# A change to a kernel

A Trainium2 kernel in Tile. Each change is traced through the code before it is run; then its result is given, and at the end why.

## The inputs

From the reference program:

~~~python
D_MODEL = 1024
BATCH = 1
SEQ = 512
DEPTH = 2
MEM_LEN = 256
EPS = 1e-6
NEG_INF = -1e30
FORCE_SCORE = 1e4
CONV_CH = 512
CONV_WIDTH = 31
NSA_HEADS = 8
NSA_KV_GROUPS = 2
NSA_HEAD_DIM = 64
CMP_BLOCK = 32
CMP_STRIDE = 16
CMP_HIDDEN = 256
SLC_BLOCK = 64
N_SELECT = 16
WINDOW = 512
NSA_QBLOCK = 64
MLA_HEADS = 4
Q_RANK = 384
KV_RANK = 256
QK_NOPE = 128
QK_ROPE = 64
V_DIM = 128
ROPE_THETA = 10000.0
ATTN_QBLOCK = 128
REL_BUCKETS = 32
REL_MAX_DIST = 128
XATTN_HEADS = 4
XATTN_HEAD_DIM = 128
FFN_HIDDEN = -(-8 * D_MODEL // (3 * 256)) * 256
IN_SIZES = (2 * CONV_CH, NSA_HEADS * NSA_HEAD_DIM, 6 * NSA_KV_GROUPS * NSA_HEAD_DIM, 3 * NSA_HEADS, Q_RANK, KV_RANK, QK_ROPE, 3 * D_MODEL)
IN_COLS = 2 * CONV_CH + NSA_HEADS * NSA_HEAD_DIM + 6 * NSA_KV_GROUPS * NSA_HEAD_DIM + 3 * NSA_HEADS + Q_RANK + KV_RANK + QK_ROPE + 3 * D_MODEL
kernel_name = 'hybrid_conformer_nsa_mla_block'
~~~

The reference program's inputs, by name, type and shape:

~~~text
x: float32 [1, 512, 1024]
mem: float32 [1, 256, 1024]
positions: int32 [1, 512]
rel_bias: float32 [32, 8]
norm_mix: float32 [2, 1024]
norm_xattn: float32 [2, 1024]
norm_mem: float32 [2, 1024]
norm_ffn: float32 [2, 1024]
norm_final: float32 [1024]
w_in: float32 [2, 1024, 6104]
conv_w: float32 [2, 31, 512]
conv_b: float32 [2, 512]
conv_ln_g: float32 [2, 512]
conv_ln_b: float32 [2, 512]
w_branch_conv: float32 [2, 512, 1024]
cmp_pos_k: float32 [2, 32, 64]
cmp_w1_k: float32 [2, 2048, 256]
cmp_b1_k: float32 [2, 256]
cmp_w2_k: float32 [2, 256, 64]
cmp_pos_v: float32 [2, 32, 64]
cmp_w1_v: float32 [2, 2048, 256]
cmp_b1_v: float32 [2, 256]
cmp_w2_v: float32 [2, 256, 64]
w_branch_nsa: float32 [2, 512, 1024]
mla_norm_q: float32 [2, 384]
mla_norm_kv: float32 [2, 256]
w_uq: float32 [2, 384, 768]
w_ukv: float32 [2, 256, 1024]
w_branch_mla: float32 [2, 512, 1024]
w_out: float32 [2, 1024, 1024]
w_xq: float32 [2, 1024, 512]
w_xkv: float32 [2, 1024, 1024]
w_xo: float32 [2, 512, 1024]
w_gate_up: float32 [2, 1024, 5632]
w_down: float32 [2, 2816, 1024]
~~~

## The kernel

This version passes the check below. Parts that the changes do not touch are left out, as marked.

~~~python
import math
from contextlib import ExitStack
import concourse.bass as bass
import concourse.tile as tile
from concourse import mybir
from concourse._compat import with_exitstack
F32 = mybir.dt.float32
F32R = mybir.dt.float32r
I32 = mybir.dt.int32
AF = mybir.ActivationFunctionType
OP = mybir.AluOpType
PSUM = bass.MemoryType.PSUM
DRAM = bass.MemoryType.DRAM
L = 2
T = 512
D = 1024
NT = T // 128
KD = D // 128
MEM = 256
EPS = 1e-6
NEG = -1e30
CH = 512
TAPS = 31
# ... lines 24 to 27 left out
Z_A, Z_B, Z_Q = 0, 512, 1024
Z_KC, Z_VC, Z_KS, Z_VS, Z_KW, Z_VW = 1536, 1664, 1792, 1920, 2048, 2176
Z_G, Z_CQ, Z_CKV, Z_KR = 2304, 2328, 2712, 2968
Z_M = 3032
def pieces(value, bits, n):
    out = []
    for _ in range(n - 1):
# ... lines 35 to 41 left out
def kernel_body(ctx, tc, x, mem, positions, rel_bias, norm_mix, norm_xattn, norm_mem, norm_ffn, norm_final,
# ... lines 43 to 46 left out
                      c_ident, c_flip, c_onehot, c_freq, out, dbg=None):
    nc = tc.nc
    cst = ctx.enter_context(tc.tile_pool(name="cst", bufs=1))
# ... lines 50 to 57 stand in the diff
    def bank(tag, name=None):
        return ps.tile([128, 512], F32, name=name or f"ps_{tag}", tag=tag, bufs=PBUFS[tag])
    def f(ap):
        return ap.bitcast(F32)
    def mm3(o, lh, ll, rh, rl, start, stop):
        nc.tensor.matmul(o, lh, rh, start=start, stop=False)
        nc.tensor.matmul(o, lh, rl, start=False, stop=False)
        nc.tensor.matmul(o, ll, rh, start=False, stop=stop)
    def hilo(hi, lo, src, scale=None):
        if scale is None:
            nc.scalar.copy(hi, src)
            nc.vector.tensor_tensor(lo, src, f(hi), op=OP.subtract)
        else:
            nc.scalar.activation(hi, src, AF.Copy, scale=scale)
            nc.vector.scalar_tensor_tensor(lo, src, scale, f(hi), op0=OP.mult, op1=OP.subtract)
    def load(parts):
        raw = new("raw", (128, 2048))
        for view, src in parts(raw):
            nc.sync.dma_start(view, src)
        return raw
    def unit(src, shape):
        n = math.prod(shape)
        h = new("wh", (128, 1024), F32R)
        l = new("wl", (128, 1024), F32R)
        names = " ".join("abc"[:len(shape)])
        kw = dict(zip("abc", shape))
        hv = h[:, :n].rearrange(f"p ({names}) -> p {names}", **kw) if len(shape) > 1 else h[:, :n]
        lv = l[:, :n].rearrange(f"p ({names}) -> p {names}", **kw) if len(shape) > 1 else l[:, :n]
        hilo(hv, lv, src)
# ... lines 87 to 93 stand in the diff
    def fm_blocks(w, cols, kt):
        per = 2048 // (kt * 128)
        for i in range(0, len(cols), per):
            c = cols[i:i + per]
            n = len(c)
            def parts(raw):
                rv = raw[:, :kt * n * 128].rearrange("p (k c) -> p k c", k=kt)
                j = 0
                while j < n:
                    e = j + 1
                    while e < n and c[e] == c[e - 1] + 128:
                        e += 1
                    yield (rv[:, :, j * 128:e * 128],
                           w[:, c[j]:c[j] + (e - j) * 128].rearrange("(k p) c -> p k c", p=128))
                    j = e
            raw = load(parts)
# ... lines 110 to 115 stand in the diff
            for k in range(kt):
                xh, xl = xs(k)
                mm3(o[:, c0:c1], wh[:, k, :], wl[:, k, :], xh[:, c0:c1], xl[:, c0:c1], k == 0, k == kt - 1)
    ident = cst.tile([128, 128], F32, name="ident")
# ... lines 120 to 122 left out
    mhalf = cst.tile([128, 8], F32, name="mhalf")
# ... lines 124 to 127 left out
    bd = dr.tile([2, 128, 4, 512], F32, name="bd")
# ... lines 129 to 139 left out
    def rstd_of(ss, n):
# ... lines 141 to 143 left out
        else:
            nc.vector.tensor_scalar(r[:, 0:1], ss[:, 0:1], EPS, None, op0=OP.add)
        nc.gpsimd.tensor_tensor(r[:, 1:2], r[:, 0:1], mhalf[:, 0:1], op=OP.pow)
        return r[:, 1:2]
    def norm_rows(halves, g):
# ... lines 149 to 155 stand in the diff
        for i, xh in enumerate(halves):
            nc.vector.scalar_tensor_tensor(hn[i], xh, r, g[:, i * 512:(i + 1) * 512], op0=OP.mult, op1=OP.mult)
        return hn
    def turn(src, n):
        tp = bank("t")
# ... lines 161 to 163 left out
    def norm_to_hT(halves, g, t):
        for i, h in enumerate(norm_rows(halves, g)):
            tp = turn(h, 4).rearrange("p (k c) -> p k c", k=4)
            hilo(hTh[:, 4 * i:4 * i + 4, t * 128:(t + 1) * 128], hTl[:, 4 * i:4 * i + 4, t * 128:(t + 1) * 128], tp)
    def show(name, ap, view=None):
        if dbg is not None and name in dbg:
            dst = dbg[name] if view is None else view(dbg[name])
            nc.gpsimd.dma_start(dst, ap)
# ... lines 172 to 174 left out
    def rotary_tables():
        pi = cst.tile([128, NT], I32, name="pos_i")
        nc.scalar.dma_start(pi, positions.rearrange("o (t p) -> p (o t)", p=128))
        fq = cst.tile([128, 32], F32, name="freq")
# ... lines 179 to 186 stand in the diff
        for e in (17, 6, 0):
            period = 2.0 * math.pi * 2.0 ** e
            nc.vector.tensor_scalar(k, a, 1.0 / period, magic, op0=OP.mult, op1=OP.add)
            nc.vector.tensor_scalar(k, k, magic, None, op0=OP.subtract)
# ... lines 191 to 207 left out
        for c0, c1 in ((0, 512), (512, NBIAS)):
# ... lines 209 to 223 left out
    seen = cst.tile([128, 1], F32, name="seen")
# ... lines 225 to 230 left out
        units = list(units) if tail is None else units
        held = []
# ... lines 233 to 263 left out
    def mix(l, x_src, g_mix, x_now):
        W = w_in[l]
# ... lines 266 to 268 left out
        for i, vec in enumerate((conv_b, conv_ln_g, conv_ln_b)):
            nc.scalar.dma_start(v1[i * 4:i * 4 + 4, 128:256], vec[l].rearrange("(m p) -> m p", p=128))
        for i, vec in enumerate((cmp_pos_k, cmp_pos_v)):
# ... lines 272 to 282 left out
        vT = new("vT", (128, 176))
        nc.vector.tensor_scalar(vT[:, 0:124], tv[:, 0:124], 0.5, None, op0=OP.mult)
        nc.vector.tensor_copy(vT[:, 124:173], tv[:, 124:173])
        cw = vT[:, 0:124].rearrange("p (m j) -> p m j", m=4)
        cb, lg, lb = vT[:, 124:128], vT[:, 128:132], vT[:, 132:136]
# ... lines 288 to 294 stand in the diff
            w = sum(c1 - c0 for c0, c1 in cols)
            for k0 in range(0, KD, 4):
                def parts(raw):
                    rv = raw[:, :4 * w].rearrange("p (k c) -> p k c", k=4)
# ... lines 299 to 303 left out
                rv = load(parts)[:, :4 * w].rearrange("p (k c) -> p k c", k=4)
                for k in range(0, 4, 2):
                    h, lo = unit(rv[:, k:k + 2, :], (2, w))
                    yield [(k0 + k + i, h[:, i, :], lo[:, i, :]) for i in range(2)]
# ... lines 308 to 314 stand in the diff
            nc.vector.tensor_tensor(d4[:, :, 0, :], s4[:, :, 1, :],
                                    nsinT[:, t, None, :].to_broadcast([128, n, 32]), op=OP.mult)
            nc.vector.tensor_tensor(d4[:, :, 1, :], s4[:, :, 0, :],
                                    sinT[:, t, None, :].to_broadcast([128, n, 32]), op=OP.mult)
# ... lines 319 to 331 left out
        tp = bank("t")
        for t in range(NT):
            nc.tensor.transpose(tp[0:64, t * 128:(t + 1) * 128], krot[:, t * 64:(t + 1) * 64], ident)
# ... lines 335 to 343 stand in the diff
            nc.gpsimd.memset(u[:, 0:TAPS - 1], 0.0)
            th = new("ca", name="th")
            nc.scalar.activation(th, p, AF.Tanh, scale=0.5)
            nc.vector.scalar_tensor_tensor(u[:, TAPS - 1:], th, 1.0, pa, op0=OP.add, op1=OP.mult)
            c = new("ca", name="ca")
            us[m] = c
            tc.cur_priority += 100000
            nc.vector.tensor_scalar(c, u[:, 0:T], cw[:, m, 0:1], cb[:, m:m + 1], op0=OP.mult, op1=OP.add)
# ... lines 352 to 359 stand in the diff
        sq = []
# ... lines 361 to 367 stand in the diff
            hilo(lat[i][0], lat[i][1], p, gl[:, i:i + 1])
            if i in (2, 4):
                if i == 2:
                    means = bank("mm")
# ... lines 372 to 376 left out
                sq = []
        cqT, ckvT = lat[:3], lat[3:]
        rst = new("rst", (128, 16))
        nc.vector.tensor_scalar(rst[:, 8:16], means[:, 0:8], EPS, None, op0=OP.add)
# ... lines 381 to 394 stand in the diff
                                 w_ukv[l].rearrange("(k p) c -> p k c", p=128))])
        rv = raw.rearrange("p (k h c) -> p k h c", k=2, h=4)
        wkh = new("wh", (128, 1024), F32R), new("wl", (128, 1024), F32R)
        wvh = new("wh", (128, 1024), F32R), new("wl", (128, 1024), F32R)
        for k in range(2):
            for w, c0 in ((wkh, 0), (wvh, 128)):
                hilo(w[0][:, k * 512:(k + 1) * 512].rearrange("p (h c) -> p h c", h=4),
                     w[1][:, k * 512:(k + 1) * 512].rearrange("p (h c) -> p h c", h=4), rv[:, k, :, c0:c0 + 128])
        for h in range(4):
            p = bank("mm")
            for k in range(2):
# ... lines 406 to 412 stand in the diff
            p = bank("mm")
            s = slice(t * 128, (t + 1) * 128)
# ... lines 415 to 420 left out
        raw = load(lambda raw: [(raw[:, k * 256:(k + 1) * 256].rearrange("p (h c) -> p h c", h=4),
# ... lines 422 to 424 left out
        for t in range(NT):
            p = bank("mm")
            s = slice(t * 128, (t + 1) * 128)
# ... lines 428 to 434 stand in the diff
        qpe = [None] * 4
        for m in range(2):
            tp = bank("mm")
# ... lines 438 to 443 left out
        for h0 in range(0, 4, 2):
            raw = load(lambda raw: [(raw[:, k * 256:(k + 1) * 256].rearrange("p (h c) -> p h c", h=2),
                                     wq[:, k, h0:h0 + 2, 0:128]) for k in range(3)])
            wn = unit(raw[:, 0:768].rearrange("p (k c) -> p k c", k=3), (3, 256))
            for h in range(h0, h0 + 2):
                p = bank("mm")
                c = slice((h - h0) * 128, (h - h0 + 1) * 128)
                for k in range(3):
# ... lines 452 to 465 stand in the diff
                S = bank("s")
                o = S[:, 0:n]
                nc.tensor.matmul(o, qn[h][0][:, q], kn[h][0][:, 0:n], start=True, stop=False)
                nc.tensor.matmul(o, qn[h][0][:, q], kn[h][1][:, 0:n], start=False, stop=False)
# ... lines 470 to 476 stand in the diff
                                               scalar=-NEG, op0=OP.add, op1=OP.min, accum_out=s[:, 0:1])
                nc.scalar.activation(p[:, 0:n], p[:, 0:n], AF.Exp, bias=s[:, 0:1], scale=-1.0, accum_out=s[:, 1:2])
# ... lines 479 to 484 stand in the diff
                for i in range(j, NT):
                    nc.tensor.transpose(tp[:, i * 128:(i + 1) * 128], P[i][:, j * 128:(j + 1) * 128], ident)
# ... lines 487 to 509 stand in the diff
                        o = slice(q * 64, q * 64 + 64)
                        base = p[r]
                        view = bass.AP(tensor=base.tensor, offset=base.offset + q,
                                       ap=[list(base.ap[0]), [2, 16], [16, NCMP]])
                        nc.vector.tensor_tensor(xv[o], view, pos2[i][o][:, :, None].to_broadcast([64, 16, NCMP]),
                                                op=OP.add)
                    hilo(xt[:, 0, :, g * NCMP:(g + 1) * NCMP], xt[:, 1, :, g * NCMP:(g + 1) * NCMP], xv)
                X.append(xt)
            elif i < 4:
                for g in range(2):
                    K2[i - 2][g] = (new("op", dt=F32R), new("op", dt=F32R))
                    stack_k(K2[i - 2][g][0], K2[i - 2][g][1], p, g == 1)
            else:
                for o in range(2):
                    h = 2 * (i - 4) + o
                    Q2[h] = new("op", dt=F32R)
                    stack_q(Q2[h], p, o == 1, 0.125)
        kc = new("kc", (128, 2, 2, 32), F32R)
        nc.vector.memset(f(kc), 0.0)
        vc = new("vc", (32, 2, 128), F32R)
        nc.vector.memset(f(vc), 0.0)
        def w2_parts(w, reps):
            def parts(raw):
                rv = raw[:, :reps * 128].rearrange("p (k r c) -> p k r c", k=2, r=reps)
                for r in range(reps):
# ... lines 535 to 573 stand in the diff
                o = bank("s")
                for k in range(2):
                    mm3(o[:, 0:n], w2k[0][:, k, :], w2k[1][:, k, :], hT[:, 0, k, 0:n], hT[:, 1, k, 0:n],
                        k == 0, k == 1)
                ov = o[:, 0:n].rearrange("p (g c) -> p g c", g=2)
                hilo(kc[:, 0, :, 0:NCMP], kc[:, 1, :, 0:NCMP], ov)
            else:
                raw2 = load(w2_parts(cmp_w2_v[l], 1))
                w2v = unit2(raw2[:, 0:128].rearrange("p (k c) -> p k c", k=2), (2, 64))
                o = bank("s")
                for g in range(2):
                    c = slice(g * NCMP, (g + 1) * NCMP)
                    for k in range(2):
                        mm3(o[0:NCMP, g * 64:(g + 1) * 64], hT[:, 0, k, c], hT[:, 1, k, c], w2v[0][:, k, :],
# ... lines 588 to 709 stand in the diff
                    continue
                nc.vector.scalar_tensor_tensor(gt, gt, 1.0, y, op0=OP.add, op1=OP.mult)
                nc.vector.tensor_tensor(acc[m], acc[m], gt, op=OP.add)
# ... lines 713 to 753 stand in the diff
            raw = load(lambda raw: [(raw.rearrange("p (k c) -> p k c", k=2),
                                     w[k0 * 128:(k0 + 2) * 128, :].rearrange("(k p) c -> p k c", p=128))])
# ... lines 756 to 758 left out
    def residual(acts, kt, w, xs, after, tail=2):
        tags = ("t", "t", "s", "s", "mm", "mm", "mm", "pv")
        accs = [bank(tag) for tag in tags]
        held = []
        def run(group, t):
            for c in range(2):
                for k, wh, wl in group:
                    xh, xl = acts(k)
# ... lines 767 to 784 left out
        xs = []
# ... lines 786 to 795 left out
    xs = load_x(xin)
    g_mix = load_gain(norm_mix[0])
    for l in range(L):
        fin = mix(l, x_src, g_mix, lambda t: xs[t])
        xs = load_x(x_src)
        gm = load_gain(norm_mem[l])
        mT = [(new("op", dt=F32R), new("op", dt=F32R)) for _ in range(4)]
# ... lines 803 to 809 stand in the diff
                tp = turn(h, 4).rearrange("p (k c) -> p k c", k=4)
                for k in range(2):
# ... lines 812 to 819 left out
        for h, wu in enumerate(fm_blocks(w_xkv[l], [128 * h for h in range(4)], KD)):
# ... lines 821 to 828 left out
        for k0 in range(0, KD, 4):
# ... lines 830 to 843 left out
        for wu in fm_blocks(w_xq[l], [128 * h for h in range(4)], KD):
# ... lines 845 to 851 left out
        for m in range(2):
            P = []
            for i in range(NT):
                q = slice(i * 128, (i + 1) * 128)
                S = bank("s")
                for o in range(2):
                    c = slice(o * 256, (o + 1) * 256)
                    mm3(S[:, c], qx[2 * m + o][0][:, q], qx[2 * m + o][1][:, q], kx[m][0][:, c], kx[m][1][:, c],
                        True, True)
                s = new("st", (128, 8), name="sx")
# ... lines 862 to 868 stand in the diff
                                         accum_out=s[:, 4 + o:5 + o])
                nc.vector.reciprocal(s[:, 6:8], s[:, 4:6])
# ... lines 871 to 874 left out
            for o in range(2):
                h = 2 * m + o
                pv = bank("pv")
                for t in range(2):
                    tp = bank("t")
# ... lines 880 to 890 left out
        last = l == L - 1
# ... lines 892 to 911 left out
        cols = []
# ... lines 913 to 915 left out
        for i, wu in enumerate(fm_blocks(w_gate_up[l], cols, KD)):
            m = 2 * (i // 4) + i % 2
# ... lines 918 to 924 stand in the diff
                a = pg[m]
                nc.vector.tensor_tensor(a, a, p, op=OP.mult)
# ... lines 927 to 965 left out
def kernel(**inputs):
# ... lines 967 to 974 left out
    for name, a in given.items():
        a = _np.ascontiguousarray(a)
        arrays[f"in_{name}_dram"] = a
        args.append(nc.dram_tensor(f"in_{name}_dram", a.shape, _mybir.dt.from_np(a.dtype), kind="ExternalInput").ap())
    for i, (shape, dtype) in enumerate(_OUTS):
        dt = _mybir.dt.from_np(_np.dtype(dtype))
        args.append(nc.dram_tensor(f"out_{i}_dram", shape, dt, kind="ExternalOutput").ap())
# ... lines 982 to 985 left out
~~~

## The check

Each version is built for the chip and then run in the instruction-level simulator with its race detector on. The run must end, and the outputs must be finite and agree with the reference within bounds. A version can fail by a data race, a semaphore race, a deadlock, NaN or inf, wrong values, a read of memory that it has not written, or a refusal by the build. The simulator fills memory that was never written with NaN and refuses most reads of bytes that still belong to an earlier tile. Tile gives a tile its slot at its first write; tiles of one tag take their slots in the order in which the code first writes them, while other ready work may be reordered; a deadlock over slots is found when the kernel is built.

## Change 1, to the kernel above

~~~diff
--- before.py
+++ after.py
@@ -50,8 +50,8 @@
     sb = ctx.enter_context(tc.tile_pool(name="sb", bufs=1))
     ps = ctx.enter_context(tc.tile_pool(name="ps", bufs=1, space=PSUM))
     dr = ctx.enter_context(tc.tile_pool(name="dr", bufs=1, space=DRAM))
-    BUFS = {"op": 36, "P": 6, "PTh": 2, "PTl": 2, "raw": 2, "wh": 3, "wl": 3, "o8": 1, "u": 2, "ca": 4, "BT": 1,
-            "st": 16, "st2": 8, "gB": 1, "vec": 1, "kc": 1, "vc": 1, "g24": 1, "rst": 1, "vT": 1, "gm": 2}
+    BUFS = {"op": 44, "PTh": 2, "PTl": 2, "raw": 2, "wh": 3, "wl": 3, "o8": 1, "u": 2, "ca": 4, "BT": 1,
+            "st": 16, "st2": 8, "gB": 1, "vec": 1, "kc": 1, "vc": 1, "g24": 1, "rst": 1, "vT": 1}
     PBUFS = {"mm": 3, "pv": 1, "s": 2, "t": 2}
     def new(tag, shape=(128, 512), dt=F32, name=None):
         return sb.tile(list(shape), dt, name=name or tag, tag=tag, bufs=BUFS[tag])
@@ -87,7 +87,7 @@
         return hv, lv
     def unit2(src, shape):
         n = math.prod(shape)
-        w = new("P", (128, 2, 256), F32R, name="w2")
+        w = new("op", (128, 2, 256), F32R, name="w2")
         v = [w[:, i, :n].rearrange("p (a b) -> p a b", a=shape[0]) for i in range(2)]
         hilo(v[0], v[1], src)
         return v
@@ -110,6 +110,30 @@
             rv = raw[:, :kt * n * 128].rearrange("p (k c) -> p k c", k=kt)
             for j in range(n):
                 yield unit(rv[:, :, j * 128:(j + 1) * 128], (kt, 128))
+    def ahead(units):
+        units = iter(units)
+        last = next(units)
+        for u in units:
+            yield last
+            last = u
+        yield last
+    def weave(main, filler):
+        due = 0.0
+        for want in main:
+            due += want
+            while due > 0.0:
+                got = next(filler, None)
+                if got is None:
+                    break
+                due -= got
+        for _ in filler:
+            pass
+    def fm_steps(o, wu, xs, kt):
+        wh, wl = wu
+        for k in range(kt):
+            xh, xl = xs(k)
+            mm3(o, wh[:, k, :], wl[:, k, :], xh, xl, k == 0, k == kt - 1)
+            yield 0.65
     def fm_gemm(o, wu, xs, kt, cols=((0, 512),)):
         wh, wl = wu
         for c0, c1 in cols:
@@ -149,7 +173,7 @@
         ss = new("st", (128, 8), name="ss")
         hn = []
         for i, xh in enumerate(halves):
-            h = new("P", name="hn")
+            h = new("op", name="hn")
             nc.scalar.activation(h, xh, AF.Square, scale=1.0 / 32.0, accum_out=ss[:, i:i + 1])
             hn.append(h)
         r = rstd_of(ss, 2)
@@ -179,8 +203,8 @@
         nc.scalar.dma_start(fq, c_freq)
         pf = cst.tile([128, NT], F32, name="pos_f")
         nc.vector.tensor_copy(pf, pi)
-        a = new("P", name="ang")[:, 0:128].rearrange("p (t d) -> p t d", t=NT)
-        k = new("P", name="turns")[:, 0:128].rearrange("p (t d) -> p t d", t=NT)
+        a = new("op", name="ang")[:, 0:128].rearrange("p (t d) -> p t d", t=NT)
+        k = new("op", name="turns")[:, 0:128].rearrange("p (t d) -> p t d", t=NT)
         for t in range(NT):
             nc.vector.tensor_scalar(a[:, t, :], fq, pf[:, t:t + 1], None, op0=OP.mult)
         magic = 1.5 * 2.0 ** 23
@@ -288,7 +312,7 @@
         pos2 = [vT[:, 136:152], vT[:, 152:168]]
         gl = vT[:, 168:173]
         g24 = new("g24", (128, NT, 24))
-        krot = new("P", name="krot")
+        krot = new("op", name="krot")
         V = [[new("op", dt=F32R) for g in range(2)] for b in range(2)]
         Vv = [[V[b][g].rearrange("p (j c) -> p j c", j=4) for g in range(2)] for b in range(2)]
         def x_units(n, cols):
@@ -308,7 +332,7 @@
         def rope(dst, src, n, t):
             s4 = src.rearrange("p h (q d) -> p h q d", q=2)
             d4 = dst.rearrange("p h (q d) -> p h q d", q=2)
-            tmp = new("P", name="rt")
+            tmp = new("op", name="rt")
             nc.vector.tensor_tensor(tmp[:, 0:n * 64].rearrange("p (h d) -> p h d", d=32),
                                     src.rearrange("p h (q d) -> p (h q) d", q=2),
                                     cosT[:, t, None, :].to_broadcast([128, 2 * n, 32]), op=OP.mult)
@@ -335,9 +359,9 @@
         stack_k(kpe[0], kpe[1], tp, False)
         us = [None] * 4
         def conv(m):
-            for i, wu in enumerate(fm_blocks(W, [Z_A + m * 128, Z_B + m * 128], KD)):
+            for i, wu in enumerate(ahead(fm_blocks(W, [Z_A + m * 128, Z_B + m * 128], KD))):
                 p = bank("mm")
-                fm_gemm(p, wu, hx, KD)
+                yield from fm_steps(p, wu, hx, KD)
                 if i == 0:
                     pa = p
             u = new("u", (128, T + TAPS - 1))
@@ -352,8 +376,9 @@
             for j in range(1, TAPS):
                 nc.vector.scalar_tensor_tensor(c, u[:, j:j + T], cw[:, m, j:j + 1], c, op0=OP.mult, op1=OP.add)
             tc.cur_priority -= 100000
-        conv(0)
-        conv(1)
+        for m in range(2):
+            for _ in conv(m):
+                pass
         if l == 0:
             bias_tables()
         lat = []
@@ -361,7 +386,7 @@
         for i, wu in enumerate(fm_blocks(W, [Z_CQ, Z_CQ + 128, Z_CQ + 256, Z_CKV, Z_CKV + 128], KD)):
             p = bank("mm")
             fm_gemm(p, wu, hx, KD)
-            q = new("P", name="sq")
+            q = new("op", name="sq")
             nc.scalar.activation(q, p, AF.Square, scale=(384 if i < 3 else 256) ** -0.5)
             sq.append(q)
             lat.append((new("op", dt=F32R), new("op", dt=F32R)))
@@ -381,14 +406,13 @@
         nc.gpsimd.tensor_tensor(rst[:, 0:8], rst[:, 8:16], mhalf, op=OP.pow)
         sc = (128 + 64) ** -0.5
         nc.vector.tensor_scalar(rst[:, 8:12], rst[:, 0:4], -sc, None, op0=OP.mult)
-        dg = new("P", name="dg")
+        dg = new("op", name="dg")
         for t in range(NT):
             nc.vector.tensor_scalar(dg[:, t * 128:(t + 1) * 128], ident, rst[:, 4 + t:5 + t], None, op0=OP.mult)
         p = bank("mm")
         nc.tensor.matmul(p, ones, dg, start=True, stop=True)
-        rk = new("gm", name="rk")
+        rk = new("op", name="rk")
         nc.scalar.copy(rk, p)
-        conv(2)
         kn = [None] * 4
         Vm = [None] * NT
         raw = load(lambda raw: [(raw.rearrange("p (k c) -> p k c", k=2),
@@ -406,7 +430,7 @@
                 c = slice(k * 512 + h * 128, k * 512 + (h + 1) * 128)
                 mm3(p, wkh[0][:, c], wkh[1][:, c], ckvT[k][0], ckvT[k][1], k == 0, k == 1)
             kn[h] = (new("op", dt=F32R), new("op", dt=F32R))
-            kf = new("P", name="kf")
+            kf = new("op", name="kf")
             nc.vector.tensor_tensor(kf, p, rk, op=OP.mult)
             hilo(kn[h][0], kn[h][1], kf)
         for t in range(NT):
@@ -428,7 +452,7 @@
             for k in range(3):
                 mm3(p[:, 0:256], cqT[k][0][:, s], cqT[k][1][:, s], wp[0][:, k, :], wp[1][:, k, :], k == 0, k == 2)
             if t % 2 == 0:
-                qr2 = new("P", name="qr")
+                qr2 = new("op", name="qr")
             qr = qr2[:, (t % 2) * 256:(t % 2 + 1) * 256]
             rope(qr.rearrange("p (h d) -> p h d", h=4), p[:, 0:256].rearrange("p (h d) -> p h d", h=4), 4, t)
             qrot.append(qr)
@@ -452,14 +476,12 @@
                     mm3(p, wn[0][:, k, c], wn[1][:, k, c], cqT[k][0], cqT[k][1], k == 0, k == 2)
                 qn[h] = (new("op", dt=F32R), new("op", dt=F32R))
                 hilo(qn[h][0], qn[h][1], p)
-        conv(3)
         o_mla = []
-        mask = new("gm", name="mask")
+        mask = new("op", name="mask")
         nc.gpsimd.memset(mask, 0.0)
         nc.gpsimd.affine_select(out=mask, in_=mask, pattern=[[-1, 512]], compare_op=OP.is_ge, fill=NEG, base=384,
                                 channel_multiplier=1)
-        for h in range(4):
-            P = []
+        def mla_soft(h, P):
             for i in range(NT):
                 n = (i + 1) * 128
                 q = slice(i * 128, (i + 1) * 128)
@@ -470,7 +492,7 @@
                 nc.tensor.matmul(o, qn[h][1][:, q], kn[h][0][:, 0:n], start=False, stop=False)
                 nc.tensor.matmul(o, qpe[h][:, q], kpe[0][:, 0:n], start=False, stop=False)
                 nc.tensor.matmul(o, qpe[h][:, q], kpe[1][:, 0:n], start=False, stop=True)
-                p = new("P")
+                p = new("op")
                 s = new("st", (128, 8), name="s1")
                 nc.vector.tensor_tensor_reduce(out=p[:, 0:n], in0=o, in1=mask[:, 512 - n:512],
                                                scale=rst[:, 8 + i:9 + i],
@@ -479,6 +501,8 @@
                 nc.vector.reciprocal(s[:, 2:3], s[:, 1:2])
                 nc.scalar.activation(p[:, 0:n], p[:, 0:n], AF.Copy, scale=s[:, 2:3])
                 P.append(p)
+                yield 1.0
+        def mla_out(h, P):
             pv = bank("pv")
             for j in range(NT):
                 tp = bank("t")
@@ -487,23 +511,34 @@
                 r = slice(j * 128, 512)
                 ph, pl = new("PTh", dt=F32R), new("PTl", dt=F32R)
                 hilo(ph[:, r], pl[:, r], tp[:, r])
+                yield 1.3
                 c = slice(h * 128, (h + 1) * 128)
                 mm3(pv[:, r], Vm[j][0][:, c], Vm[j][1][:, c], ph[:, r], pl[:, r], j == 0, j == NT - 1)
             o_mla.append((new("op", dt=F32R, name="om"), new("op", dt=F32R, name="om")))
             hilo(o_mla[h][0], o_mla[h][1], pv)
+        def mla():
+            P = [[] for _ in range(4)]
+            yield from mla_soft(0, P[0])
+            for h in range(4):
+                if h < 3:
+                    yield from mla_soft(h + 1, P[h + 1])
+                else:
+                    yield 2.0
+                yield from mla_out(h, P[h])
         X = []
         K2 = [[None, None], [None, None]]
         Q2 = [None] * HEADS
         cols = [Z_KC, Z_VC, Z_KS, Z_KW] + [Z_Q + 128 * i for i in range(4)]
-        blocks = fm_blocks(W, cols, KD)
+        blocks = ahead(fm_blocks(W, cols[:6], KD))
+        blocks1 = fm_blocks(W, cols[6:], KD)
         def nsa_block(i):
-            wu = next(blocks)
+            wu = next(blocks if i < 6 else blocks1)
             p = bank("mm")
-            fm_gemm(p, wu, hx, KD)
+            yield from fm_steps(p, wu, hx, KD)
             if i < 2:
                 xt = new(("o8", "BT")[i], (128, 2, 16, 64), F32R, name="xt")
                 for g in range(2):
-                    xf = new("u", (128, T + TAPS - 1), name="xf")
+                    xf = new("op", name="xf")
                     xv = xf[:, 0:496].rearrange("p (k c) -> p k c", k=16)
                     r = slice(g * 64, g * 64 + 64)
                     for q in range(2):
@@ -535,39 +570,46 @@
                     yield rv[:, :, r, :], w.rearrange("(k p) c -> p k c", p=128)
             return parts
         n = 2 * NCMP
+        hid = []
         def compress_in(i):
             w1 = (cmp_w1_k[l], cmp_w1_v[l])[i]
             xt = X[i]
+            def units():
+                for k0 in range(0, 16, 8):
+                    raw = load(lambda raw: [(raw.rearrange("p (k c) -> p k c", k=8),
+                                             w1[k0 * 128:(k0 + 8) * 128, :].rearrange("(k p) c -> p k c", p=128))])
+                    rv = raw.rearrange("p (k c) -> p k c", k=8)
+                    for k1 in range(0, 8, 4):
+                        yield k0 + k1, unit(rv[:, k1:k1 + 4, :], (4, 256))
             p = bank("mm")
-            for k0 in range(0, 16, 8):
-                raw = load(lambda raw: [(raw.rearrange("p (k c) -> p k c", k=8),
-                                         w1[k0 * 128:(k0 + 8) * 128, :].rearrange("(k p) c -> p k c", p=128))])
-                rv = raw.rearrange("p (k c) -> p k c", k=8)
-                for k1 in range(0, 8, 4):
-                    wh, wl = unit(rv[:, k1:k1 + 4, :], (4, 256))
-                    for k2 in range(4):
-                        k = k0 + k1 + k2
-                        mm3(p[0:n, 0:256], xt[:, 0, k, 0:n], xt[:, 1, k, 0:n], wh[:, k2, :], wl[:, k2, :],
-                            k == 0, k == 15)
-            return p
-        def compress_out(i, p):
-            b1 = new("P", name="b1")[0:64, 0:256]
+            for k1, (wh, wl) in ahead(units()):
+                for k2 in range(4):
+                    k = k1 + k2
+                    mm3(p[0:n, 0:256], xt[:, 0, k, 0:n], xt[:, 1, k, 0:n], wh[:, k2, :], wl[:, k2, :],
+                        k == 0, k == 15)
+                    yield 0.33
+            hid.append(p)
+        def compress_out(i):
+            p = hid[i]
+            b1 = new("op", name="b1")[0:64, 0:256]
             vec = (cmp_b1_k, cmp_b1_v)[i]
             nc.scalar.dma_start(b1, bass.AP(tensor=vec.tensor, offset=vec[l].offset, ap=[[0, 64], [1, 256]]))
-            h1 = new("P", name="h1")[0:64, 0:256]
-            u = new("P", name="gu")[0:64, 0:256]
+            h1 = new("op", name="h1")[0:64, 0:256]
+            u = new("op", name="gu")[0:64, 0:256]
             nc.vector.tensor_tensor(h1[0:n], p[0:n, 0:256], b1[0:n], op=OP.add)
             nc.vector.tensor_tensor(u[0:n], h1[0:n], h1[0:n], op=OP.mult)
             nc.vector.tensor_scalar(u[0:n], u[0:n], 0.044715, 1.0, op0=OP.mult, op1=OP.add)
             nc.vector.tensor_tensor(u[0:n], u[0:n], h1[0:n], op=OP.mult)
             nc.scalar.activation(u[0:n], u[0:n], AF.Tanh, scale=math.sqrt(2.0 / math.pi))
             nc.vector.scalar_tensor_tensor(h1[0:n], u[0:n], 1.0, h1[0:n], op0=OP.add, op1=OP.mult)
+            yield 4.0
             tp = bank("t")
             for k in range(2):
                 nc.tensor.transpose(tp[:, k * 64:k * 64 + n], h1[0:n, k * 128:(k + 1) * 128], ident[0:n, 0:n])
-            hT = new("P", (128, 2, 2, 64), F32R, name="h1T")
+            hT = new("op", (128, 2, 2, 64), F32R, name="h1T")
             tv = tp[:, 0:128].rearrange("p (k c) -> p k c", k=2)[:, :, 0:n]
             hilo(hT[:, 0, :, 0:n], hT[:, 1, :, 0:n], tv, 0.5)
+            yield 1.5
             if i == 0:
                 raw2 = load(w2_parts(cmp_w2_k[l], 2))
                 w2k = unit2(raw2[:, 0:256].rearrange("p (k c) -> p k c", k=2), (2, 128))
@@ -588,122 +630,171 @@
                             w2v[1][:, k, :], k == 0, k == 1)
                 ov = o[0:NCMP, 0:128].rearrange("p (g c) -> p g c", g=2)
                 hilo(vc[0:NCMP, :, 0:64], vc[0:NCMP, :, 64:128], ov)
-        nsa_block(0)
-        nsa_block(1)
-        c0 = compress_in(0)
-        c1 = compress_in(1)
-        for i in range(2, 8):
-            nsa_block(i)
-        compress_out(0, c0)
-        compress_out(1, c1)
+        def beside_mla():
+            yield from conv(2)
+            yield from nsa_block(0)
+            yield from nsa_block(1)
+            yield from conv(3)
+            yield from compress_in(0)
+            yield from compress_in(1)
+        weave(mla(), beside_mla())
+        def keys():
+            for i in range(2, 6):
+                yield from nsa_block(i)
+        def compress():
+            yield from compress_out(0)
+            yield from compress_out(1)
+        weave(compress(), keys())
         o_nsa = new("o8", (128, 4, T), name="o_nsa")
-        for g in range(2):
-            BT = new("BT", (128, 4, 512))
-            nc.sync.dma_start(BT, bd[g])
-            for i in range(NT):
-                n = (i + 1) * 128
-                q = slice(i * 128, (i + 1) * 128)
-                pv = bank("pv")
-                gates = g24[:, i, g * 12:(g + 1) * 12].rearrange("p (h b) -> p h b", b=3)
-                first = True
-                nb = 8 * (i + 1) - 1
+        BTs = [None, None]
+        pvs = {}
+        def bias_of(g):
+            BTs[g] = new("BT", (128, 4, 512))
+            nc.sync.dma_start(BTs[g], bd[g])
+        def gates_for(g, i):
+            return g24[:, i, g * 12:(g + 1) * 12].rearrange("p (h b) -> p h b", b=3)
+        def cmp_soft(g, i, P):
+            BT = BTs[g]
+            q = slice(i * 128, (i + 1) * 128)
+            gates = gates_for(g, i)
+            nb = 8 * (i + 1) - 1
+            S = bank("s")
+            Sv = S[:, 0:128].rearrange("p (h c) -> p h c", h=4)
+            for h in range(4):
+                for w in range(2):
+                    nc.tensor.matmul(Sv[:, h, :], Q2[4 * g + h][:, q], kc[:, w, g, :], start=w == 0, stop=w == 1)
+            A = new("op", name="Pc")
+            Av = A[:, 0:128].rearrange("p (h c) -> p h c", h=4)
+            if nb < 32:
+                nc.gpsimd.memset(A[:, 0:128], 0.0)
+            b0 = 415 - 128 * i
+            nc.vector.tensor_tensor(Av[:, :, 0:nb], Sv[:, :, 0:nb], BT[:, :, b0:b0 + 16 * nb - 15:16], op=OP.add)
+            m4 = new("st", (128, 8), name="m4")
+            nc.vector.tensor_reduce(m4[:, 0:4], Av[:, :, 0:nb], axis=mybir.AxisListType.X, op=OP.max)
+            nc.vector.tensor_tensor(Av[:, :, 0:nb], Av[:, :, 0:nb],
+                                    m4[:, 0:4, None].to_broadcast([128, 4, nb]), op=OP.subtract)
+            nc.scalar.activation(Av[:, :, 0:nb], Av[:, :, 0:nb], AF.Exp)
+            nc.vector.tensor_reduce(m4[:, 4:8], Av[:, :, 0:nb], axis=mybir.AxisListType.X, op=OP.add)
+            nc.vector.reciprocal(m4[:, 4:8], m4[:, 4:8])
+            nc.vector.tensor_tensor(m4[:, 4:8], m4[:, 4:8], gates[:, :, 0], op=OP.mult)
+            if i == 0:
+                nc.vector.tensor_scalar(m4[:, 4:8], m4[:, 4:8], seen, None, op0=OP.mult)
+            nc.vector.tensor_tensor(Av[:, :, 0:nb], Av[:, :, 0:nb],
+                                    m4[:, 4:8, None].to_broadcast([128, 4, nb]), op=OP.mult)
+            P.append(Av)
+            yield 0.7
+        def cmp_out(g, i, P):
+            pv = pvs[g, i] = bank("pv")
+            tp = bank("t")
+            for h in range(4):
+                nc.tensor.transpose(tp[0:32, h * 128:(h + 1) * 128], P[0][:, h, :], ident)
+            ph, pl = new("PTh", dt=F32R), new("PTl", dt=F32R)
+            hilo(ph[0:32], pl[0:32], tp[0:32])
+            yield 1.0
+            nc.tensor.matmul(pv, vc[:, g, :], ph[0:32], start=True, stop=False)
+            nc.tensor.matmul(pv, vc[:, g, :], pl[0:32], start=False, stop=False)
+        def big_soft(g, i, b, P):
+            BT = BTs[g]
+            n = (i + 1) * 128
+            q = slice(i * 128, (i + 1) * 128)
+            ka, kb = K2[b][g]
+            s8 = new("st", (128, 8), name="s8")
+            m8 = new("st", (128, 8), name="m8")
+            for h in range(4):
                 S = bank("s")
-                Sv = S[:, 0:128].rearrange("p (h c) -> p h c", h=4)
-                for h in range(4):
-                    for w in range(2):
-                        nc.tensor.matmul(Sv[:, h, :], Q2[4 * g + h][:, q], kc[:, w, g, :], start=w == 0, stop=w == 1)
-                A = new("P", name="Pc")
-                Av = A[:, 0:128].rearrange("p (h c) -> p h c", h=4)
-                if nb < 32:
-                    nc.gpsimd.memset(A[:, 0:128], 0.0)
-                b0 = 415 - 128 * i
-                nc.vector.tensor_tensor(Av[:, :, 0:nb], Sv[:, :, 0:nb], BT[:, :, b0:b0 + 16 * nb - 15:16], op=OP.add)
-                m4 = new("st", (128, 8), name="m4")
-                nc.vector.tensor_reduce(m4[:, 0:4], Av[:, :, 0:nb], axis=mybir.AxisListType.X, op=OP.max)
-                nc.vector.tensor_tensor(Av[:, :, 0:nb], Av[:, :, 0:nb],
-                                        m4[:, 0:4, None].to_broadcast([128, 4, nb]), op=OP.subtract)
-                nc.scalar.activation(Av[:, :, 0:nb], Av[:, :, 0:nb], AF.Exp)
-                nc.vector.tensor_reduce(m4[:, 4:8], Av[:, :, 0:nb], axis=mybir.AxisListType.X, op=OP.add)
-                nc.vector.reciprocal(m4[:, 4:8], m4[:, 4:8])
-                nc.vector.tensor_tensor(m4[:, 4:8], m4[:, 4:8], gates[:, :, 0], op=OP.mult)
-                if i == 0:
-                    nc.vector.tensor_scalar(m4[:, 4:8], m4[:, 4:8], seen, None, op0=OP.mult)
-                nc.vector.tensor_tensor(Av[:, :, 0:nb], Av[:, :, 0:nb],
-                                        m4[:, 4:8, None].to_broadcast([128, 4, nb]), op=OP.mult)
+                nc.tensor.matmul(S[:, 0:n], Q2[4 * g + h][:, q], ka[:, 0:n], start=True, stop=False)
+                nc.tensor.matmul(S[:, 0:n], Q2[4 * g + h][:, q], kb[:, 0:n], start=False, stop=True)
+                p = new("op")
+                nc.vector.tensor_tensor_reduce(out=p[:, 0:n], in0=S[:, 0:n], in1=BT[:, h, 512 - n:512],
+                                               scale=-1.0, scalar=-NEG, op0=OP.add, op1=OP.min,
+                                               accum_out=m8[:, h:h + 1])
+                nc.scalar.activation(p[:, 0:n], p[:, 0:n], AF.Exp, bias=m8[:, h:h + 1], scale=-1.0,
+                                     accum_out=s8[:, h:h + 1])
+                P.append(p)
+                yield 0.2 + 0.2 * i
+            nc.vector.reciprocal(s8[:, 4:8], s8[:, 0:4])
+            nc.vector.tensor_tensor(s8[:, 4:8], s8[:, 4:8], gates_for(g, i)[:, :, 1 + b], op=OP.mult)
+            for h in range(4):
+                nc.scalar.activation(P[h][:, 0:n], P[h][:, 0:n], AF.Copy, scale=s8[:, 4 + h:5 + h])
+        def big_out(g, i, b, P):
+            pv = pvs[g, i]
+            for j in range(i + 1):
                 tp = bank("t")
                 for h in range(4):
-                    nc.tensor.transpose(tp[0:32, h * 128:(h + 1) * 128], Av[:, h, :], ident)
+                    nc.tensor.transpose(tp[:, h * 128:(h + 1) * 128], P[h][:, j * 128:(j + 1) * 128], ident)
                 ph, pl = new("PTh", dt=F32R), new("PTl", dt=F32R)
-                hilo(ph[0:32], pl[0:32], tp[0:32])
-                nc.tensor.matmul(pv, vc[:, g, :], ph[0:32], start=True, stop=False)
-                nc.tensor.matmul(pv, vc[:, g, :], pl[0:32], start=False, stop=False)
-                for b in range(2):
-                    ka, kb = K2[b][g]
-                    s8 = new("st", (128, 8), name="s8")
-                    m8 = new("st", (128, 8), name="m8")
-                    P = []
-                    for h in range(4):
-                        S = bank("s")
-                        nc.tensor.matmul(S[:, 0:n], Q2[4 * g + h][:, q], ka[:, 0:n], start=True, stop=False)
-                        nc.tensor.matmul(S[:, 0:n], Q2[4 * g + h][:, q], kb[:, 0:n], start=False, stop=True)
-                        p = new("P")
-                        nc.vector.tensor_tensor_reduce(out=p[:, 0:n], in0=S[:, 0:n], in1=BT[:, h, 512 - n:512],
-                                                       scale=-1.0, scalar=-NEG, op0=OP.add, op1=OP.min,
-                                                       accum_out=m8[:, h:h + 1])
-                        nc.scalar.activation(p[:, 0:n], p[:, 0:n], AF.Exp, bias=m8[:, h:h + 1], scale=-1.0,
-                                             accum_out=s8[:, h:h + 1])
-                        P.append(p)
-                    nc.vector.reciprocal(s8[:, 4:8], s8[:, 0:4])
-                    nc.vector.tensor_tensor(s8[:, 4:8], s8[:, 4:8], gates[:, :, 1 + b], op=OP.mult)
-                    for h in range(4):
-                        nc.scalar.activation(P[h][:, 0:n], P[h][:, 0:n], AF.Copy, scale=s8[:, 4 + h:5 + h])
-                    for j in range(i + 1):
-                        tp = bank("t")
-                        for h in range(4):
-                            nc.tensor.transpose(tp[:, h * 128:(h + 1) * 128], P[h][:, j * 128:(j + 1) * 128], ident)
-                        ph, pl = new("PTh", dt=F32R), new("PTl", dt=F32R)
-                        hilo(ph, pl, tp)
-                        nc.tensor.matmul(pv, Vv[b][g][:, j, :], ph, start=False, stop=False)
-                        nc.tensor.matmul(pv, Vv[b][g][:, j, :], pl, start=False, stop=b == 1 and j == i)
-                half = new("P", name="oh")
+                hilo(ph, pl, tp)
+                yield 1.3
+                nc.tensor.matmul(pv, Vv[b][g][:, j, :], ph, start=False, stop=False)
+                nc.tensor.matmul(pv, Vv[b][g][:, j, :], pl, start=False, stop=b == 1 and j == i)
+            if b == 1:
+                q = slice(i * 128, (i + 1) * 128)
+                half = new("op", name="oh")
                 nc.scalar.copy(half[0:64], pv[64:128])
                 hv = half.rearrange("p (m o c) -> p m o c", m=2, o=2)
                 vv = pv.rearrange("p (m o c) -> p m o c", m=2, o=2)
                 for o in range(2):
                     nc.vector.tensor_tensor(o_nsa[o * 64:(o + 1) * 64, 2 * g:2 * g + 2, q], vv[0:64, :, o, :],
                                             hv[0:64, :, o, :], op=OP.add)
-        show(f"o_nsa{l}", o_nsa)
+        def nsa():
+            steps = [(g, i, b) for g in range(2) for i in range(NT) for b in (None, 0, 1)]
+            def soft(s, P):
+                g, i, b = s
+                if i == 0 and b is None:
+                    bias_of(g)
+                    if g == 1:
+                        for m in (6, 7):
+                            for _ in nsa_block(m):
+                                pass
+                return cmp_soft(g, i, P) if b is None else big_soft(g, i, b, P)
+            def outs(s, P):
+                g, i, b = s
+                return cmp_out(g, i, P) if b is None else big_out(g, i, b, P)
+            Ps = {s: [] for s in steps}
+            yield from soft(steps[0], Ps[steps[0]])
+            for a, b in zip(steps, steps[1:] + [None]):
+                if b is not None:
+                    yield from soft(b, Ps[b])
+                else:
+                    yield 4.0
+                yield from outs(a, Ps[a])
         def split4(src):
             r = []
             for k in range(4):
                 r.append((new("op", dt=F32R), new("op", dt=F32R)))
                 hilo(r[k][0], r[k][1], src[k])
             return r
-        def gates_of(b):
-            for wu in fm_blocks(W, [Z_M + b * D + 128 * m for m in range(KD)], KD):
-                p = bank("mm")
-                fm_gemm(p, wu, hx, KD)
-                yield p
-        def branch_of(w, act):
+        def branch_units(w):
             for c0 in range(0, D, 512):
                 raw = load(lambda raw: [(raw.rearrange("p (k c) -> p k c", k=4),
                                          w[:, c0:c0 + 512].rearrange("(k p) c -> p k c", p=128))])
                 rv = raw.rearrange("p (k c) -> p k c", k=4)
                 for c in range(0, 512, 256):
-                    wh, wl = unit(rv[:, :, c:c + 256], (4, 256))
-                    for e in range(0, 256, 128):
-                        p = bank("mm")
-                        for k in range(4):
-                            mm3(p, wh[:, k, e:e + 128], wl[:, k, e:e + 128], act[k][0], act[k][1], k == 0, k == 3)
-                        yield p
+                    yield unit(rv[:, :, c:c + 256], (4, 256))
         acc = []
         fin = []
         def merge(b, w, act):
-            br = branch_of(w, act)
-            for m, p in enumerate(gates_of(b)):
-                gt = new("gm")
+            gates = fm_blocks(W, [Z_M + b * D + 128 * m for m in range(KD)], KD)
+            branch = branch_units(w)
+            def units():
+                for m in range(KD):
+                    yield next(gates)
+                    if m % 2 == 0:
+                        yield next(branch)
+            st = ahead(units())
+            for m in range(KD):
+                wu = next(st)
+                p = bank("mm")
+                yield from fm_steps(p, wu, hx, KD)
+                gt = new("op")
                 nc.scalar.activation(gt, p, AF.Tanh, scale=0.5)
-                y = next(br)
+                if m % 2 == 0:
+                    wh, wl = next(st)
+                y = bank("mm")
+                e = m % 2 * 128
+                for k in range(4):
+                    mm3(y, wh[:, k, e:e + 128], wl[:, k, e:e + 128], act[k][0], act[k][1], k == 0, k == 3)
+                    yield 0.65
                 if b == 2:
                     acc.append(new("op", name="acc"))
                     nc.vector.scalar_tensor_tensor(acc[m], gt, 1.0, y, op0=OP.add, op1=OP.mult)
@@ -713,41 +804,48 @@
                 if b == 1:
                     fin.append((new("op", dt=F32R), new("op", dt=F32R)))
                     hilo(fin[m][0], fin[m][1], acc[m], 0.5)
-        merge(2, w_branch_mla[l], o_mla)
-        cn = []
-        for t in range(NT):
-            tp = bank("mm")
+        cS = []
+        def conv_norm():
+            cn = []
+            for t in range(NT):
+                tp = bank("mm")
+                for m in range(4):
+                    nc.tensor.transpose(tp[:, m * 128:(m + 1) * 128], us[m][:, t * 128:(t + 1) * 128], ident)
+                st = new("st2", (128, 8), name="bn")
+                mv = new("st2", (128, 8), name="mv")
+                nc.vector.bn_stats(st[:, 0:6], tp)
+                nc.vector.bn_aggr(mv[:, 0:2], st[:, 0:6])
+                nc.vector.tensor_scalar(mv[:, 2:3], mv[:, 1:2], EPS, None, op0=OP.add)
+                nc.gpsimd.tensor_tensor(mv[:, 3:4], mv[:, 2:3], mhalf[:, 0:1], op=OP.pow)
+                c = new("op", name="cn")
+                nc.vector.tensor_scalar(c, tp, mv[:, 0:1], mv[:, 3:4], op0=OP.subtract, op1=OP.mult)
+                cn.append(c)
+                yield 0.4
+            hb = new("st2", (128, 8), name="hb")
+            nc.vector.tensor_scalar(hb[:, 0:4], lg, 0.5, None, op0=OP.mult)
+            nc.vector.tensor_scalar(hb[:, 4:8], lb, 0.5, None, op0=OP.mult)
+            cT = []
             for m in range(4):
-                nc.tensor.transpose(tp[:, m * 128:(m + 1) * 128], us[m][:, t * 128:(t + 1) * 128], ident)
-            st = new("st2", (128, 8), name="bn")
-            mv = new("st2", (128, 8), name="mv")
-            nc.vector.bn_stats(st[:, 0:6], tp)
-            nc.vector.bn_aggr(mv[:, 0:2], st[:, 0:6])
-            nc.vector.tensor_scalar(mv[:, 2:3], mv[:, 1:2], EPS, None, op0=OP.add)
-            nc.gpsimd.tensor_tensor(mv[:, 3:4], mv[:, 2:3], mhalf[:, 0:1], op=OP.pow)
-            c = new("op", name="cn")
-            nc.vector.tensor_scalar(c, tp, mv[:, 0:1], mv[:, 3:4], op0=OP.subtract, op1=OP.mult)
-            cn.append(c)
-        hb = new("st2", (128, 8), name="hb")
-        nc.vector.tensor_scalar(hb[:, 0:4], lg, 0.5, None, op0=OP.mult)
-        nc.vector.tensor_scalar(hb[:, 4:8], lb, 0.5, None, op0=OP.mult)
-        cT = []
-        for m in range(4):
-            tp = bank("mm")
-            for t in range(NT):
-                nc.tensor.transpose(tp[:, t * 128:(t + 1) * 128], cn[t][:, m * 128:(m + 1) * 128], ident)
-            y = new("ca", name="cy")
-            th = new("u", (128, T + TAPS - 1), name="cth")
-            nc.vector.tensor_scalar(y, tp, lg[:, m:m + 1], lb[:, m:m + 1], op0=OP.mult, op1=OP.add)
-            nc.scalar.activation(th[:, 0:T], tp, AF.Tanh, bias=hb[:, 4 + m:5 + m], scale=hb[:, m:m + 1])
-            nc.vector.scalar_tensor_tensor(y, th[:, 0:T], 1.0, y, op0=OP.add, op1=OP.mult)
-            cT.append(y)
-        cS = []
-        for k in range(4):
-            cS.append((new("op", dt=F32R), new("op", dt=F32R)))
-            hilo(cS[k][0], cS[k][1], cT[k], 0.5)
-        merge(0, w_branch_conv[l], cS)
-        merge(1, w_branch_nsa[l], split4([o_nsa[:, k, :] for k in range(4)]))
+                tp = bank("mm")
+                for t in range(NT):
+                    nc.tensor.transpose(tp[:, t * 128:(t + 1) * 128], cn[t][:, m * 128:(m + 1) * 128], ident)
+                y = new("ca", name="cy")
+                th = new("u", (128, T + TAPS - 1), name="cth")
+                nc.vector.tensor_scalar(y, tp, lg[:, m:m + 1], lb[:, m:m + 1], op0=OP.mult, op1=OP.add)
+                nc.scalar.activation(th[:, 0:T], tp, AF.Tanh, bias=hb[:, 4 + m:5 + m], scale=hb[:, m:m + 1])
+                nc.vector.scalar_tensor_tensor(y, th[:, 0:T], 1.0, y, op0=OP.add, op1=OP.mult)
+                cT.append(y)
+                yield 0.4
+            for k in range(4):
+                cS.append((new("op", dt=F32R), new("op", dt=F32R)))
+                hilo(cS[k][0], cS[k][1], cT[k], 0.5)
+        def beside_nsa():
+            yield from merge(2, w_branch_mla[l], o_mla)
+            yield from conv_norm()
+            yield from merge(0, w_branch_conv[l], cS)
+        weave(nsa(), beside_nsa())
+        for _ in merge(1, w_branch_nsa[l], split4([o_nsa[:, k, :] for k in range(4)])):
+            pass
         return fin
     def row_units(w, kt):
         for k0 in range(0, kt, 2):
@@ -803,7 +901,7 @@
         for t in range(2):
             hs = []
             for c in range(2):
-                h = new("P", name="mr")
+                h = new("op", name="mr")
                 nc.sync.dma_start(h, mem[0, t * 128:(t + 1) * 128, c * 512:(c + 1) * 512])
                 hs.append(h)
             for i, h in enumerate(norm_rows(hs, gm)):
@@ -862,7 +960,7 @@
                 nc.vector.tensor_reduce(s[:, 0:2], S.rearrange("p (o c) -> p o c", o=2), axis=mybir.AxisListType.X,
                                         op=OP.max)
                 nc.vector.tensor_scalar(s[:, 2:4], s[:, 0:2], -sc, None, op0=OP.mult)
-                p = new("P")
+                p = new("op")
                 for o in range(2):
                     c = slice(o * 256, (o + 1) * 256)
                     nc.scalar.activation(p[:, c], S[:, c], AF.Exp, bias=s[:, 2 + o:3 + o], scale=sc,
@@ -918,7 +1016,7 @@
             p = bank("mm")
             fm_gemm(p, wu, hx, KD, ((0, 384), (384, 512)) if i == 0 else ((0, 512),))
             if i % 4 < 2:
-                s = new("P", name="sg")
+                s = new("op", name="sg")
                 nc.scalar.activation(s, p, AF.Silu)
                 pg[m] = s
             else:
~~~

### Trace

1. Hunks in order.
   - Pools: `P` (6) and `gm` (2) vanish and `op` goes 36 to 44. `raw` stays 2, `wh`/`wl` 3, `mm` 3, `pv` 1, `s` 2, `t` 2.
   - `unit2`, `hn`, `ang`, `turns`, `krot`, `rt`, `sq`, `dg`, `rk`, `kf`, `qr`, `mask`, `mr`, `sg` and others are retagged to `op`.
   - New helpers `ahead` (one unit prefetched), `weave`, `fm_steps`.
   - `conv`, `nsa_block`, `compress_in`, `compress_out` become generators; `xf` moves from `u` to `op`.
   - MLA is split into `mla_soft`/`mla_out` and woven with `beside_mla`; NSA is split into `cmp_*`/`big_*` and woven with `beside_nsa`.
   - `blocks1 = fm_blocks(W, cols[6:], KD)` is new; blocks 6 and 7 run inside `soft` when g is 1.
   - `merge` takes gate and branch units from two generators through one `ahead`.

2. Space. The removed 6 + 2 tiles of [128, 512] equal the 8 added to `op`; `unit2`'s (128, 2, 256) and `h1T`'s (128, 2, 2, 64) fit that size. No growth.

3. Are the PSUM banks enough in the first weave? `conv` holds `pa` and the second `p`, two of three `mm`. `mla` uses `s`, `t`, `pv`, and `pv` is released by the `hilo` into `o_mla[h]` before the next head's `pv` is first written. `compress_in` leaves two `mm` banks in `hid`, and `keys` needs the third only. Enough.

4. Do accumulation groups interleaved by `yield` disturb each other? Each `bank()` is a whole 2 KiB bank, and the Trainium skill's PSUM page confines the clearing by a first matmul to its own bank and quadrants. `fm_steps` groups and the `pv` group sit in different banks. That closes.

5. Weight slots in the first weave. `nsa_block(1)` calls `next(blocks)`; `ahead` has then pulled unit 2, so one `wh` is held and the raw of columns (2, 3) is held for unit 3. `conv(3)` loads one further raw (second slot) and two units (`wh` total 3). In `compress_in`, raw k0=0 uses the second slot, and raw k0=8 is loaded only after both units of k0=0 are written. `wh`: unit 2, u0, u1; u2 comes after u0's matmuls. Both tags are exactly full, with no surplus demand.

6. `compress`/`keys` weave: `cols[:6]` keeps at most one raw partly used, and `raw2` is consumed at once by `unit2`. Two slots suffice.

7. `op` live count in the NSA weave, on printed lines: V 4, `K2` 8, `Q2` 4, `o_mla` 8, two score sets and `Pc` about 9, `acc` up to 8, `gt` 1. That is 42 at the worst. By g=1 the first group's `Q2` and `K2` are released, before blocks 6 and 7 write four more. Some `op` tiles stand in left-out lines (such as `qpe`), so the MLA count cannot be formed fully.

8. The weights in the NSA weave: what does `merge` hold when `nsa_block(6)` is emitted? `units()` gives the order g0, b0, g1, g2, b1, g3, g4, b2, g5, g6, b3, g7. A gate raw holds `per = 2048 // (8 * 128)` = 2 columns: (0,1), (2,3), (4,5), (6,7). A branch raw holds two units: (b0, b1), then (b2, b3). Thus two generators may each leave a raw half used.

9. Where is the filler at that point? `soft((1, 0, None))` runs after softs 0 to 11 and outs 0 to 10. The wants of g=0 are:
   - `cmp`: 4 × (0.7 + 1.0) = 6.8.
   - `big_soft`: 8 × (0.2 + 0.4 + 0.6 + 0.8) = 16.
   - `big_out`: 2 × 1.3 × (1 + 2 + 3 + 4) = 26.

   The sum is 48.8, less the last out's 5.2, giving 43.6. Every filler step in `merge` gives 0.65; 67 steps give 43.55 and leave due at 0.05, so 68 steps are taken. One m takes 8 + 4 = 12 steps, so 68 = 5 × 12 + 8: `merge(2)` is paused in m=5 after its eighth gate step. Step 67 would also be in m=5, so rounding does not matter.

10. What has been pulled at m=5? m=4 took g4 (prefetch b2), then b2 (prefetch g5); m=5 took g5, and `ahead` pulled g6. Hence raw (6,7) is loaded and g6's unit written, with g7's unit still to be read from it. Raw (b2, b3) is loaded, b2's unit written, and b3's unit still to be read from it. Both `raw` slots have readers that the code has not yet emitted. On `wh`: b2 (m=5's branch matmuls outstanding) and g6 are held; g5's matmuls are all emitted. One `wh` slot is available.

11. `nsa_block(6)` executes `wu = next(blocks if i < 6 else blocks1)`. `blocks1` has never been started, so it calls `load`, `raw = new("raw", (128, 2048))`, and the `nc.sync.dma_start` is that tile's first write. It needs a third raw slot, and `BUFS` gives 2.

12. Can reordering free one? Raw (6,7) is released only after `hilo` for g7, and raw (b2, b3) only after `hilo` for b3. Both write `new("wh")` tiles that the code writes after the `wh` tiles of blocks 6 and 7. Tiles of one tag are first written in code order, so b3's and g7's `wh` must follow block 6's `wh`. Block 6's `wh` is computed by `unit(rv...)` from the new raw. The cycle is: new raw waits for b3 or g7; these wait for block 6's `wh`; that waits for the new raw. The free third `wh` slot cannot help, since block 6's tile is next in line for it.

13. Does an earlier pull of `blocks1` break the cycle? Its only other use is `nsa_block(7)`, later. The loop `for _ in nsa_block(m): pass` runs both blocks to their end inside `soft`, before the filler resumes. No earlier load exists.

14. Remaining places. `conv_norm` writes `cy` in `ca` after all the transposes that read `us`; four slots serve. `BT` for g=1 is written by DMA after the last `big_soft` of g=0, which reads the old one, so its release is already emitted. `pv` of (1, 0) is first written in `cmp_out`, after (0, 3)'s `big_out` reads it out. `half` is written on 0:64 and read on 0:64. New operands keep earlier engines and memories; the GpSimd ones stay in SBUF.

15. Weighing. The values and PSUM order look preserved, and nothing printed shows a race or an unwritten read. The one firm fault is the slot cycle over `raw` and `wh` at blocks 6 and 7. It follows from fixed Python emission order and not from timing, so it should be met when the kernel is built. The forecast is a deadlock over slots.

Verdict before the run: it deadlocks (chance of passing: 6 in 100).

### Result

The version deadlocked.

~~~text
DeadlockException: Deadlock detected!
Tile kc_9328 (needed by I-9329, InstMemset from kernel.py::563) is waiting for a slot of tag 'kc' (without tag= or offset=, a tile's tag is its name) of pool 'sb' (bufs=1); all of that tag's slots are held by kc_1221.
Tile vc_9330 (needed by I-9331, InstMemset from kernel.py::565) is waiting for a slot of tag 'vc' (without tag= or offset=, a tile's tag is its name) of pool 'sb' (bufs=1); all of that tag's slots are held by vc_1223.
Tile gB_5001 (needed by I-5002, InstDMACopy from kernel.py::162) is waiting for a slot of tag 'gB' (without tag= or offset=, a tile's tag is its name) of pool 'sb' (bufs=1); all of that tag's slots are held by gB_4927.
Tile raw_3110 (needed by I-3111, InstDMACopy from kernel.py::76) is waiting for a slot of tag 'raw' (without tag= or offset=, a tile's tag is its name) of pool 'sb' (bufs=2); all of that tag's slots are held by raw_2913, raw_3042.
If the tiles on a line above must be live at the same time, raise bufs= for their tag or give some of them another tag.
  line 1080, in kernel: with _tile.TileContext(nc) as tc:
~~~

## Trying a fix

Steps 11 and 12 found this: `raw_3110` is very likely the load of `blocks1`, and `raw_2913` and `raw_3042` the half-read branch and gate tiles. The `kc`, `vc` and `gB` lines follow. Block 6 needs another slot; tag `BT` has that size and is idle there.

~~~diff
--- before.py
+++ after.py
@@ -71,6 +71,6 @@
             nc.scalar.activation(hi, src, AF.Copy, scale=scale)
             nc.vector.scalar_tensor_tensor(lo, src, scale, f(hi), op0=OP.mult, op1=OP.subtract)
-    def load(parts):
-        raw = new("raw", (128, 2048))
+    def load(parts, tag="raw"):
+        raw = new(tag, (128, 2048))
         for view, src in parts(raw):
             nc.sync.dma_start(view, src)
@@ -92,5 +92,5 @@
         hilo(v[0], v[1], src)
         return v
-    def fm_blocks(w, cols, kt):
+    def fm_blocks(w, cols, kt, tag="raw"):
         per = 2048 // (kt * 128)
         for i in range(0, len(cols), per):
@@ -107,5 +107,5 @@
                            w[:, c[j]:c[j] + (e - j) * 128].rearrange("(k p) c -> p k c", p=128))
                     j = e
-            raw = load(parts)
+            raw = load(parts, tag)
             rv = raw[:, :kt * n * 128].rearrange("p (k c) -> p k c", k=kt)
             for j in range(n):
@@ -531,5 +531,5 @@
         cols = [Z_KC, Z_VC, Z_KS, Z_KW] + [Z_Q + 128 * i for i in range(4)]
         blocks = ahead(fm_blocks(W, cols[:6], KD))
-        blocks1 = fm_blocks(W, cols[6:], KD)
+        blocks1 = fm_blocks(W, cols[6:], KD, "BT")
         def nsa_block(i):
             wu = next(blocks if i < 6 else blocks1)
@@ -742,9 +742,9 @@
                 g, i, b = s
                 if i == 0 and b is None:
-                    bias_of(g)
                     if g == 1:
                         for m in (6, 7):
                             for _ in nsa_block(m):
                                 pass
+                    bias_of(g)
                 return cmp_soft(g, i, P) if b is None else big_soft(g, i, b, P)
             def outs(s, P):
~~~

Every reader of the first `BT` is emitted before block 6, and both units leave the borrowed tile before `bias_of(1)` writes its own, so the cycle loses its `raw` edge without growth in space. The risk is `wh`: after 68 filler steps b2 and g6 hold two of three slots, and block 6 takes g5's. Later `op` demand in left-out lines may hide a second deadlock. A pass is likelier than not. Chance of passing: 77 in 100.

The patched version passed the check.

The pass confirms that taking block 6's weights from tag `BT` breaks the slot cycle; it was not run on a chip. The patch cures the fault, and blocks 6 and 7 keep their place. Given up is an overlap: their load waits for the last readers of group 0's bias, and group 1's bias load for both units.

## Why change 1 failed

The rule is Tile's, and the section on the check states it: tiles of one tag are first written in code order. A load made while another generator is paused therefore needs a slot whose remaining readers do not themselves wait for that load, as b3's and g7's `wh` tiles do here behind block 6's. Before the change, all eight blocks ran before any `merge` began.

On a chip. The build stops while the instructions are being ordered, so no program exists and nothing reaches a chip.

The trace in hindsight. Steps 8 to 12 decided it, and by the real cause; steps 8 to 11 hold on recount. Step 9 is right that rounding does not matter to the deadlock.

The patched version's pass agrees with the free `wh` slot of step 10. Step 7 rested partly on left-out lines for the count of `op`; the message names no `op` tile, and the patched version keeps 44.

To carry over. When a generator that loads through a small tag is run while another that loads through the same tag is paused at a `yield`, count the slots the paused one still owes readers at that point, for each tag they share. Then check whether those readers' own output tiles come later in the code order of a shared tag than the newcomer's.
